# Transformer layer with retention, stick-breaking attention and routed experts

A Trainium2 kernel in raw Bass, and a series of changes to it. Each change is traced through the code, then its result is given.

The kernel runs one layer over 1024 tokens: an input projection with four retention heads, eight stick-breaking attention heads worked off in 96 units, an output projection with residual, and a loop over expert blocks of 168 tokens. Each engine has its own program in one block, and named counting semaphores order every hand-over between engines. The input and output projections are made from an upper and a lower part of each operand, and all matrix products sum in eight PSUM banks. Four large SBUF regions are used again from phase to phase, and expert weights, slabs and per-unit tiles rotate through slots inside them. Sync, ScalarE and Pool queues issue the DMAs, among them the gathers and accumulating scatters of the expert blocks.

## The inputs

The reference program's inputs, by name, type and shape:

~~~text
x: float32 [1, 1024, 1024]
attn_norm_g: float32 [1, 1024]
w_in: float32 [1, 1024, 3584]
ret_norm_g: float32 [1, 4, 128]
sb_q_norm_g: float32 [1, 64]
sb_k_norm_g: float32 [1, 64]
w_out: float32 [1, 1024, 1024]
ffn_norm_g: float32 [1, 1024]
w_router: float32 [1, 1024, 32]
b_router: float32 [1, 32]
w_gate_up: float32 [1, 32, 1024, 2048]
b_gate_up: float32 [1, 32, 2048]
w_down: float32 [1, 32, 1024, 1024]
b_down: float32 [1, 32, 1024]
~~~

## The kernel

This version passes the check below. Parts that the changes do not touch are left out, as marked.

~~~python
from contextlib import ExitStack
import numpy as np
import concourse.bass as bass
from concourse import mybir
F32 = mybir.dt.float32
U32 = mybir.dt.uint32
I32 = mybir.dt.int32
BF16 = mybir.dt.bfloat16
F32R = mybir.dt.float32r
ALU = mybir.AluOpType
ACT = mybir.ActivationFunctionType
X = mybir.AxisListType.X
P = 128
S = 1024
D = 1024
NT = S // P
KD = D // P
RH = 4
SH = 8
HD = 64
NIN = 3584
CH = 512
SL = 256
HT = NT // 2
NE = 32
CAP = 168
HC = CAP // 2
TOPK = 4
NB1 = -(-S // CAP) - 1
NX = TOPK * S // CAP + 1
NI = NE + NX
WIDTHS = (*range(128, CAP, 4), CAP)
IT_STEPS = 18
EPS = 1e-6
BIG = 1.0e30
GLIM = 7.0
GALPHA = 1.702
C_ID, C_NU, C_NO, C_MB, C_BO, C_LS, C_ON, C_CA = (P * i for i in range(8))
C_IO = 8 * P
C_I32 = C_IO + CAP
C_TID = C_I32 + NE
C_TIL = C_TID + NT
C_GV = C_TIL + NT
C_GO = C_GV + NT * RH
C_TH = C_GO + NT * RH
C_IX = C_TH + NB1
C_N = C_IX + NX
V_AG, V_FG, V_RG, V_SQ, V_SK, V_N = 0, 8, 16, 20, 21, 22
# ... lines 49 to 76 left out
def layer(nc, x, attn_norm_g, w_in, ret_norm_g, sb_q_norm_g, sb_k_norm_g, w_out, ffn_norm_g,
          w_router, b_router, w_gate_up, b_gate_up, w_down, b_down, consts, rope, out):
    with ExitStack() as ctx:
        ctx.enter_context(nc.allow_non_contiguous_dma(reason="small vectors"))
        ctx.enter_context(nc.allow_low_precision(reason="sums of zeros and ones, exact in bfloat16"))
        def sb(name, shape, dt=F32):
            return ctx.enter_context(nc.sbuf_tensor(name, shape, dt))
        def sem(name):
            return ctx.enter_context(nc.semaphore(name))
        with nc.sbuf_tensor("ring_r", [P, 24576], F32R) as ring_r, nc.sbuf_tensor("hx_r", [P, 8192], F32R) as hx_r, \
                nc.sbuf_tensor("mix_r", [P, 8192], F32R) as mix_r, nc.sbuf_tensor("work_r", [P, 9728], F32R) as work_r:
# ... lines 88 to 94 left out
        bank = [ctx.enter_context(nc.psum_tensor(f"bank{i}", [P, 512], F32)) for i in range(8)]
        xn_dram = nc.dram_tensor("xn_scratch", [S, D], F32, kind="Internal").ap()
# ... lines 97 to 112 left out
        def region(t, at, *shape):
            n = int(np.prod(shape))
            v = t[:, at:at + n]
            if len(shape) == 1:
                return v
            names = "abcd"[:len(shape)]
            return v.rearrange(f"p ({' '.join(names)}) -> p {' '.join(names)}",
                               **{k: s for k, s in zip(names, shape)})
# ... lines 121 to 229 left out
        z_ln = sem("z_ln")
        z_sp = sem("z_sp")
        z_const = sem("z_const")
        z_hi = sem("z_hi")
        z_lo = sem("z_lo")
        z_zero = sem("z_zero")
        z_later = sem("z_later")
        z_cum = sem("z_cum")
        z_w = sem("z_w")
        z_pv = sem("z_pv")
        z_out = sem("z_out")
        xr_in = [sem(f"xr_in{i}") for i in range(2)]
        rt_in = sem("rt_in")
        es_hi = sem("es_hi")
        es_lo = sem("es_lo")
        e_prj = sem("e_prj")
        e_x2 = sem("e_x2")
        e_sq = sem("e_sq")
# ... lines 248 to 265 left out
        bias_ok = sem("bias_ok")
        gu_in = [sem(f"gu_in{c}") for c in range(4)]
        dn_in = [sem(f"dn_in{c}") for c in range(2)]
        l_hot = sem("l_hot")
# ... lines 270 to 281 left out
        m_gs = sem("m_gs")
        m_hid = sem("m_hid")
        m_dn = sem("m_dn")
        m_y = sem("m_y")
        m_ytr = sem("m_ytr")
        m_yo = sem("m_yo")
        sc_done = sem("sc_done")
        block = ctx.enter_context(nc.Block())
        T_CHUNKS = (0, 1, 3, 4, 5)
        NSLAB = 2 * 7 * CH // SL
        groups = []
        for slab in range(NSLAB):
            th, c = slab // (NSLAB // 2), slab % (NSLAB // 2) // 2
            for s in range(2 if c in T_CHUNKS else HT):
                groups.append(dict(th=th, c=c, slab=slab, s=s, row=2 * (slab % 2) + s))
        NG = len(groups)
        end_of = {u["slab"]: g + 1 for g, u in enumerate(groups)}
        SPLIT = {g: u["slab"] + 1 for g, u in enumerate(groups)
                 if u["slab"] + 1 < NSLAB and u["s"] == (0 if u["c"] in T_CHUNKS else 1)}
        QK = [g for g, u in enumerate(groups) if u["c"] in (4, 5)]
        NORM = {g: HT + g for g in range(HT)}
        TURN = {g + 1: HT + g for g in range(HT)}
        RSTEP = {NG // 2 * th + g: (th, t) for th in range(2) for t, g in enumerate((21, 23, 25, 27, 30, 33))}
        def chunk_at(th, t):
            return HT * th + t if 0 <= t < HT else None
        units, chains = [], []
        for pair in range(SH // 2):
            for th in (1, 0):
                top = 4 * th + 3
                chains += [(2 * pair, th), (2 * pair + 1, th)]
                for b in range(top, -1, -1):
                    t0 = max(b * P, th * CH)
                    for par in range(2):
                        units.append(dict(h=2 * pair + par, th=th, b=b, par=par, t0=t0, o0=t0 - th * CH,
                                          diag=b * P >= th * CH, first=b == top, last=b == 0,
                                          step=top - b, chain=len(chains) - 2 + par))
        NU = len(units)
        def split_parts():
            def tile(i, k):
                at = (slice(None), slice(k, k + 4), slice(i * P, (i + 1) * P))
                return mixT[at], mix_hi[at], mix_lo[at]
            yield tile(0, 0)
            for nh in range(2):
                for k in range(KD):
                    at = (slice(None), k, slice(nh * CH, (nh + 1) * CH))
                    yield wo[at], wo_hi[at], wo_lo[at]
                    if nh == 0 and k == 0:
                        yield tile(0, 4)
            for i in range(1, NT):
                for k in (0, 4):
                    yield tile(i, k)
        PAIR = NU // (SH // 2)
# ... lines 334 to 372 left out
        b_rows = region(work, 4096, 3072)[0:NE]
        gu_ring = region(ring, 0, KD, 2048)
        dn_ring = region(ring, 16384, KD, D)
        xr = x[0].rearrange("(i p) d -> i p d", p=P)
# ... lines 377 to 380 left out
        rope_r = rope.rearrange("p (a h n) -> h p a n", a=2, h=2)
        gu_r = w_gate_up[0].rearrange("e (k p) (c n) -> e c p k n", p=P, n=512)
        dn_r = w_down[0].rearrange("e (k p) (c n) -> e c p k n", p=P, n=512)
        @block.sync
        def _(sp_eng):
            e = sp_eng
            def load_vectors():
                e.dma_start(vec_rows[V_AG:V_AG + 8], attn_norm_g[0].rearrange("(k p) -> k p", p=P)).then_inc(vec_in, 16)
                e.dma_start(vec_rows[V_FG:V_FG + 8], ffn_norm_g[0].rearrange("(k p) -> k p", p=P)).then_inc(vec_in, 16)
                e.dma_start(vec_rows[V_RG:V_RG + 4], ret_norm_g[0]).then_inc(vec_in, 16)
                for r, g in ((V_SQ, sb_q_norm_g), (V_SK, sb_k_norm_g)):
                    for h in range(2):
                        e.dma_start(vec_rows[r:r + 1, h * HD:(h + 1) * HD], g).then_inc(vec_in, 16)
            def load_slab(j):
                if j >= 2:
                    e.wait_ge(prj, end_of[j - 2])
                e.dma_start(w_raw[j % 2], win_r[j % (NSLAB // 2)]).then_inc(win_in[j % 2], 16)
# ... lines 398 to 403 left out
                if i == HT - 1:
                    load_slab(0)
                    e.dma_start(rope_t, rope_r[0]).then_inc(rope_in, 16)
                    load_slab(1)
            for j in range(2, NSLAB):
                load_slab(j)
                if j == 8:
                    e.wait_ge(rope_ok, 2 * RH)
                    e.dma_start(rope_t, rope_r[1]).then_inc(rope_in, 16)
            e.wait_ge(prj, NG)
            e.dma_start(wo, w_out[0].rearrange("(k p) n -> p k n", p=P)).then_inc(wo_in, 16)
            e.wait_ge(z_pv, NU)
            for c in range(2):
                e.dma_start(dn_ring[:, :, c * 512:(c + 1) * 512], dn_r[0, c]).then_inc(dn_in[c], 16)
            for i in range(NT):
                if i == NT - 1:
                    e.wait_ge(e_prj, 2 * NT)
                    for c in range(4):
                        e.dma_start(gu_ring[:, :, c * 512:(c + 1) * 512], gu_r[0, c]).then_inc(gu_in[c], 16)
                e.wait_ge(e_x2, 2 * i + 2)
                e.dma_start(outr[i], x2[:, i % 2]).then_inc(e_st[i % 2], 16)
                e.wait_ge(e_norm, i + 1)
                e.dma_start(xnr[i], xn2[:, i % 2]).then_inc(e_st[i % 2], 16)
            def load_expert(n, x_e):
                for c in range(4):
                    e.wait_ge(m_gu, n * 8 + (2 * c - 6))
                    e.dma_start(gu_ring[:, :, c * 512:(c + 1) * 512], gu_r[x_e, c]).then_inc(gu_in[c], 16)
                for c in range(2):
                    e.wait_ge(m_dn, n * 8 + (4 * c - 4))
                    e.dma_start(dn_ring[:, :, c * 512:(c + 1) * 512], dn_r[x_e, c]).then_inc(dn_in[c], 16)
            with e.Fori(1, NE) as n:
                load_expert(n, n)
            e.wait_ge(it_step, IT_STEPS)
            more = e.value_load(it_i[0:1, 1, NI - 1:NI], min_val=0, max_val=NX - 1)
            with e.If(more > 0):
                with e.Fori(NE, more + NE) as n:
                    load_expert(n, e.value_load(it_i[0:1, 0, bass.ds(n, 1)], min_val=0, max_val=NE - 1))
        @block.gpsimd
        def _(e):
# ... lines 443 to 448 left out
                    e.tensor_tensor(dst, dst, prj_tmp[:, q % 2], ALU.add).then_inc(rope_ok, 1)
                for c in range(HT * th, HT * (th + 1)):
                    e.wait_ge(r_inv, c + 1)
                    ob = o_buf[:, c % 2].rearrange("p (h n) -> p h n", h=RH)
                    rs = ret_ss[:, 2 + c % 2, :]
                    e.tensor_tensor(ob, ob, rs.unsqueeze(2).to_broadcast([P, RH, P]), ALU.mult).then_inc(r_norm, 1)
            e.wait_ge(r_mix, NT)
            e.wait_ge(prj_free, NG)
            for n, u in enumerate(units):
                lt = later[:, u["par"]]
                rng = slice(u["o0"], CH)
                if u["first"]:
                    if u["chain"] >= 2:
                        last = [m for m, w in enumerate(units) if w["chain"] == u["chain"] - 2][-1]
                        e.wait_ge(z_cum, last + 1)
                        e.wait_ge(z_later, last + 1)
                    e.memset(lt, 0.0).then_inc(z_zero, 1)
                    e.wait_ge(z_zero, u["chain"] + 1)
                elif n >= 2:
                    e.wait_ge(z_later, n - 1)
                    e.wait_ge(z_cum, n - 1)
                e.wait_ge(z_sp, n + 1)
                k = u["step"]
                e.tensor_tensor(lt[:, (k + 1) % 2, rng], lt[:, k % 2, rng], sp[:, n % 3, rng], ALU.add)\
                    .then_inc(z_later, 1)
            def gather():
                for h in range(2):
                    e.indirect_dma_start(out=xg[:, h], out_offset=None, in_=xn_dram,
                                         in_offset=bass.IndirectOffsetOnAxis(ap=idx[:, h:h + 1], axis=0)).then_inc(g_in, 16)
            e.wait_ge(e_log, NT)
# ... lines 479 to 483 left out
            e.wait_ge(e_st[1], 128)
            e.wait_ge(e_prj, 16)
            gather()
            def add_rows(n):
                e.wait_ge(sc_done, n * 32 + 16)
                e.wait_ge(m_yo, n * 4 + 4)
                e.sem_inc(pool_go, 1)
                for h in range(2):
                    e.indirect_dma_start(out=out_rows, in_=yo[:, h], in_offset=None, compute_op=ALU.add,
                                         out_offset=bass.IndirectOffsetOnAxis(ap=idx_sc[:, h:h + 1], axis=0)).then_inc(sc_done, 16)
            def block_dmas(n):
                add_rows(n)
                e.wait_ge(l_ok, n + 2)
                e.wait_ge(g_tr, n * 3 + 3)
                e.sem_inc(pool_go, 1)
                gather()
# ... lines 500 to 514 left out
        def _(e):
            e.dma_start(cst[:, :], consts).then_inc(const_in, 16)
            def square(i):
                e.wait_ge(xt_in[i % HT], 16 * (i // HT + 1))
                if i:
                    e.wait_ge(a_sq, i)
                e.activation(square_dump, x_in[i % HT], ACT.Square, accum_out=ssq[:, i:i + 1]).then_inc(a_sq, 1)
                e.wait_ge(a_ms, i + 1)
                e.activation(ms[:, i:i + 1], ms[:, i:i + 1], ACT.Sqrt).then_inc(a_root, 1)
            def upper_slab(j):
                e.wait_ge(win_in[j % 2], 16 * (j // 2 + 1))
                e.activation(w_hi[j % 2], w_raw[j % 2], ACT.Copy).then_inc(ws_hi, 1)
            def upper_tokens(th):
                e.wait_ge(a_hx, NT * (th + 1))
                if th:
                    e.wait_ge(prj, NG // 2)
                for k in range(0, KD, 2):
                    e.activation(x_hi[:, k:k + 2], x_raw[:, k:k + 2], ACT.Copy).then_inc(xs_hi, 1)
# ... lines 533 to 535 left out
            upper_tokens(0)
            for g, u in enumerate(groups):
                th, c = u["th"], u["c"]
                if g == NG // 2:
# ... lines 540 to 557 left out
                if g - 1 in QK:
# ... lines 559 to 562 left out
                    if q == 0:
                        e.wait_ge(eps_ok, 1)
                    e.activation(prj_std, bank[3][:, :], ACT.Ln, scale=1.0 / HD, bias=eps).then_inc(qk_ln, 1)
                    e.wait_ge(qk_ln, q + 1)
                    e.activation(prj_std, prj_std, ACT.Exp, scale=-0.5).then_inc(qk_inv, 1)
# ... lines 568 to 571 left out
                if g in RSTEP:
                    th, t = RSTEP[g]
                    c = chunk_at(th, t - 1)
                    if c is not None:
                        e.wait_ge(r_acc, c + 1)
                        e.activation(state, bank[7][:, :], ACT.Copy).then_inc(r_state, 1)
# ... lines 578 to 589 left out
                    c = chunk_at(th, t)
                    if c is not None:
                        e.wait_ge(r_ktr, c + 1)
                        if c >= 2:
                            e.wait_ge(r_acc, c - 1)
                        e.activation(k_tok[:, c % 2], bank[4][:, :], ACT.Copy).then_inc(r_k, 1)
            def soft_plus(n):
                u = units[n]
                rng = slice(u["o0"], CH)
                e.wait_ge(z_ok, n + 1)
                if n >= 3:
                    e.wait_ge(z_sp, n - 2)
                e.activation(soft[:, n % 3, rng], bank[n % 4][:, rng], ACT.Abs).then_inc(z_abs, 1)
                e.wait_ge(z_abs, n + 1)
                e.activation(soft[:, n % 3, rng], soft[:, n % 3, rng], ACT.Exp, scale=-1.0).then_inc(z_exp, 1)
                e.wait_ge(z_exp, n + 1)
                e.activation(soft[:, n % 3, rng], soft[:, n % 3, rng], ACT.Ln, bias=1.0).then_inc(z_ln, 1)
            def weights(n):
                u = units[n]
                rng = slice(u["o0"], CH)
                e.wait_ge(z_cum, n + 1)
                if n >= 3:
                    e.wait_ge(z_pv, n - 2)
                e.activation(wgt[:, n % 3, rng], bank[n % 4][:, rng], ACT.Exp).then_inc(z_w, 1)
            e.wait_ge(r_mix, NT)
            e.preload_act_table_set("natural_log_exp_and_others")
            for n in range(NU + 2):
                if n < NU:
                    soft_plus(n)
                if n >= 2:
                    weights(n - 2)
            e.wait_ge(z_pv, NU)
            e.wait_ge(z_lo, NU)
            e.wait_ge(z_later, NU)
            for i in range(2):
                e.dma_start(x_re[:, i], xr[i]).then_inc(xr_in[i], 16)
            e.wait_ge(wo_in, 16)
            e.wait_ge(z_out, 16)
            for raw, upper, _lower in split_parts():
                e.activation(upper, raw, ACT.Copy).then_inc(es_hi, 1)
# ... lines 630 to 649 left out
            def weigh_rows(n):
                e.wait_ge(sc_done, n * 32 + 16)
                for h in range(2):
                    for q in range(2):
                        m = 2 * h + q
                        e.wait_ge(m_ytr, n * 4 + (m + 1))
                        e.activation(yo[:, h, q * 512:(q + 1) * 512], bank[4 + m][0:HC, :], ACT.Copy,
                                     scale=w_sc[:, h:h + 1]).then_inc(m_yo, 1)
            def block_act(n):
                for f in range(KD):
                    e.wait_ge(m_gate, n * 8 + (f + 1))
                    e.wait_ge(m_gs, n * 8 + (f + 1))
                    e.activation(sg[:, f % 2], g1[:, f % 2], ACT.Sigmoid, scale=GALPHA).then_inc(m_sig, 1)
                    if f == 0:
                        weigh_rows(n)
# ... lines 665 to 672 left out
        def _(e):
# ... lines 674 to 687 left out
            def project(g):
# ... lines 689 to 693 left out
                for k in range(KD):
                    if g in (0, NG // 2) and k % 2 == 0:
                        e.wait_ge(xs_lo, 4 * u["th"] + k // 2 + 1)
                    for xs, ws in ((x_hi, w_hi), (x_lo, w_hi), (x_hi, w_lo)):
# ... lines 698 to 701 left out
                        mm = e.matmul(dst, lhs, rhs, start=k == 0 and (xs is x_hi and ws is w_hi),
                                      stop=k == KD - 1 and ws is w_lo)
                mm.then_inc(prj, 1)
            def head_sums(q):
                e.wait_ge(qk_sq, q + 1)
                if q:
                    e.wait_ge(qk_ln, q)
                e.matmul(bank[3][:, :], block_ones, prj_tmp[:, q % 2], start=True, stop=True).then_inc(qk_sum, 1)
            def retention(th, t):
                c = chunk_at(th, t - 2)
                if c is not None:
                    e.wait_ge(r_norm, c + 1)
                    e.wait_ge(r_k, HT * th + min(t, HT))
# ... lines 715 to 717 left out
                c = chunk_at(th, t - 1)
                if c is not None:
                    i = c % HT
                    e.wait_ge(r_mask, c + 1)
# ... lines 722 to 725 left out
                    for h in range(RH):
                        o = bank[6][:, h * P:(h + 1) * P]
                        mm = e.matmul(o, s_msk[:, c % 2, h * P:(h + 1) * P], rv[:, i, h * P:(h + 1) * P],
                                      start=True, stop=c == 0)
                        if c:
                            mm = e.matmul(o, rqT[:, h, i * P:(i + 1) * P], state[:, h * P:(h + 1) * P],
                                          start=False, stop=True)
                    mm.then_inc(r_out, 1)
                    for h in range(RH):
                        mm = e.matmul(bank[7][:, h * P:(h + 1) * P], k_tok[:, c % 2, h * P:(h + 1) * P],
                                      rv[:, i, h * P:(h + 1) * P], start=c == 0 and h == 0, stop=True,
                                      skip_group_check=True)
                    mm.then_inc(r_acc, 1)
                c = chunk_at(th, t)
                if c is not None:
                    if t == 0:
                        e.wait_ge(rope_ok, 2 * RH * (th + 1))
# ... lines 743 to 745 left out
                    for h in range(RH):
                        mm = e.matmul(bank[5][:, h * P:(h + 1) * P], rkT[:, h, t * P:(t + 1) * P],
                                      rqT[:, h, t * P:(t + 1) * P], start=True, stop=True)
                    mm.then_inc(r_score, 1)
                    back = HT * th + max(0, t - 1)
                    if back:
                        e.wait_ge(r_mix, back)
                    if c:
                        e.wait_ge(r_k, c)
                    if th == 0 and t == 0:
                        e.wait_ge(a_hx, 2 * NT)
                    for h in range(RH):
# ... lines 758 to 769 left out
            def score_unit(n):
                u = units[n]
                pr = slice(HD * (u["h"] % 2), HD * (u["h"] % 2) + HD)
                if n >= 4:
                    e.wait_ge(z_w, n - 3)
                b, par = u["h"] // 2 % 2, u["par"]
                e.wait_ge(z_st, 10 * (u["h"] // 2 + 1))
                keys, queries = slice(u["b"] * P, (u["b"] + 1) * P), slice(u["t0"], (u["th"] + 1) * CH)
                e.matmul(bank[n % 4][:, u["o0"]:CH], k_st[b][:, par, keys], q_st[b][:, par, queries],
                         start=True, stop=False, skip_group_check=True)
                mm = e.matmul(bank[n % 4][:, u["o0"]:CH], k_st[b][pr, par, keys], q_low[b][pr, queries],
                              start=False, stop=False, skip_group_check=True)
                if u["diag"]:
                    mm = e.matmul(bank[n % 4][:, u["o0"]:u["o0"] + P], ident_r, mask_r, start=False,
                                  stop=False, skip_group_check=True)
                mm.then_inc(z_ok, 1)
            def cumulate(n):
                u = units[n]
                cols = slice(u["o0"], CH)
                if not u["first"]:
                    e.wait_ge(z_sp, n + 1)
                    e.wait_ge(z_later, n - 1)
                    e.matmul(bank[n % 4][:, cols], neg_ones, later[:, u["par"], u["step"] % 2, cols],
                             start=False, stop=False, skip_group_check=True)
                e.wait_ge(z_hi, n + 1)
                e.matmul(bank[n % 4][:, cols], neg_upper_r, sp_hi[:, n % 3, cols], start=False,
                         stop=False, skip_group_check=True)
                e.wait_ge(z_lo, n + 1)
                e.matmul(bank[n % 4][:, cols], neg_upper_r, sp_lo[:, n % 3, cols], start=False,
                         stop=True, skip_group_check=True).then_inc(z_cum, 1)
            def values(n):
                u = units[n]
                pr = slice(HD * (u["h"] % 2), HD * (u["h"] % 2) + HD)
                e.wait_ge(z_w, n + 1)
                if u["first"] and u["chain"] >= 4:
                    e.wait_ge(z_out, u["chain"] - 3)
                e.matmul(bank[4 + u["chain"] % 4][pr, u["o0"]:CH], sv[:, u["b"], u["h"] * HD:(u["h"] + 1) * HD],
                         wgt[:, n % 3, u["o0"]:CH], start=u["first"], stop=u["last"],
                         skip_group_check=True).then_inc(z_pv, 1)
            e.wait_ge(prj_free, NG)
            e.wait_ge(r_mix, NT)
            e.wait_ge(r_state, NT)
            e.wait_ge(z_const, 3)
            for n in range(-2, NU + 2):
                if 0 <= n + 2 < NU:
                    score_unit(n + 2)
                if n >= 2:
                    values(n - 2)
                if 0 <= n < NU:
                    cumulate(n)
            e.wait_ge(wo_in, 16)
            e.wait_ge(z_out, 16)
            e.wait_ge(rt_in, 32)
            def out_proj(i):
                for nh in range(2):
                    g = 2 * i + nh
                    if g >= 4:
                        e.wait_ge(e_x2, g - 3)
                    for k in range(KD):
                        if i == 0:
                            e.wait_ge(es_lo, 10 + k + 1 if nh else (2 if k == 0 else k + 3))
                        elif nh == 0 and k == 0:
                            e.wait_ge(es_lo, 18 + 2 * i)
                        tokens, cols = slice(i * P, (i + 1) * P), slice(nh * CH, (nh + 1) * CH)
                        e.matmul(bank[g % 4][:, :], mix_hi[:, k, tokens], wo_hi[:, k, cols], start=k == 0, stop=False)
                        e.matmul(bank[g % 4][:, :], mix_lo[:, k, tokens], wo_hi[:, k, cols], start=False, stop=False)
                        mm = e.matmul(bank[g % 4][:, :], mix_hi[:, k, tokens], wo_lo[:, k, cols], start=False,
                                      stop=k == KD - 1)
                    mm.then_inc(e_prj, 1)
            def turn(i):
                e.wait_ge(e_norm, i + 1)
                for hf in range(2):
                    if i:
                        e.wait_ge(e_xf, 2 * i - 1 + hf)
                    for q in range(4):
                        k = 4 * hf + q
                        mm = e.transpose(bank[4 + hf][:, q * P:(q + 1) * P], xn2[:, i % 2, k * P:(k + 1) * P], ident)
                    mm.then_inc(e_tr, 1)
            def route(i):
                e.wait_ge(e_xf, 2 * i + 2)
                if i:
                    e.wait_ge(e_logb, 6 * i - 5)
                for k in range(KD):
                    mm = e.matmul(bank[6][:, 0:NE], xfT[:, i % 2, k, :], wr[:, k, :], start=k == 0, stop=k == KD - 1)
                mm.then_inc(e_log, 1)
# ... lines 855 to 862 left out
            e.wait_ge(e_logb, 6 * NT)
            e.matmul(bank[2][:, 0:NT * NE], before_b, f_m.rearrange("p i e -> p (i e)"), start=True, stop=False,
                     skip_group_check=True)
            for j in range(NT - 1):
                n = NT - 1 - j
                mm = e.matmul(bank[2][:, (j + 1) * NE:NT * NE].rearrange("p (i e) -> p i e", e=NE), ones_b,
                              f_m[:, j:j + 1, :].to_broadcast([P, n, NE]), start=False, stop=j == NT - 2,
                              skip_group_check=True)
            for j in range(NT):
                mm = e.matmul(bank[3][:, 0:NE], ones_b, f_m[:, j, :], start=j == 0, stop=j == NT - 1)
            mm.then_inc(f_rank, 1)
            def token_list():
                for h in range(2):
                    for i in range(NT):
                        mm = e.matmul(bank[7][0:HC, 5 * h:5 * h + 5], hot[:, i, h * HC:(h + 1) * HC], tw_s[:, i, :],
                                      start=i == 0, stop=i == NT - 1)
                mm.then_inc(l_sum, 1)
            def turn_tokens():
                for k in range(KD):
                    for h in range(2):
                        at = (k % 3) * CAP + h * HC
                        mm = e.transpose(bank[4 + k // 3][:, at:at + HC], xg[:, h, k * P:(k + 1) * P],
                                         cst[0:HC, C_ID:C_ID + HC])
                    if k in (2, 5, 7):
                        mm.then_inc(g_tr, 1)
# ... lines 888 to 902 left out
            def turn_rows(n):
                e.wait_ge(m_y, n * 8 + 2)
                e.wait_ge(l_ok, n + 1)
                for h in range(2):
                    for q in range(2):
                        for r in range(4):
                            mm = e.transpose(bank[4 + 2 * h + q][0:HC, r * P:(r + 1) * P],
                                             yT[:, 4 * q + r, h * HC:(h + 1) * HC], ident)
                        mm.then_inc(m_ytr, 1)
            def block_matmuls(n, w):
                e.wait_ge(g_xT, n * 3 + 3)
                for f in range(KD):
                    if f % 2 == 0:
                        e.wait_ge(gu_in[f // 2], n * 16 + 16)
                    e.wait_ge(m_up, n * 8 + (f + 1))
                    for part in range(2):
                        for k in range(KD):
                            mm = e.matmul(bank[f % 2][:, part * CAP:part * CAP + w],
                                          gu_ring[:, k, f * 256 + part:(f + 1) * 256:2], xT[:, k, 0:w],
                                          start=k == 0, stop=k == KD - 1)
                    mm.then_inc(m_gu, 1)
                    if f == 0:
                        turn_rows(n)
                    if f == 5:
                        e.wait_ge(l_hot, n + 2)
                        e.wait_ge(m_yo, n * 4 + 4)
                        token_list()
                def down(j, k):
                    return e.matmul(bank[2 + j % 2][:, 0:w], dn_ring[:, k, j * P:(j + 1) * P], hid[:, k, 0:w],
                                    start=k == 0, stop=k == KD - 1)
                e.wait_ge(dn_in[0], n * 16 + 16)
                e.wait_ge(m_hid, n * 8 + 9)
                e.wait_ge(m_y, n * 8 + 1)
                for k in range(KD - 1):
                    down(0, k)
                e.wait_ge(m_y, n * 8 + 2)
                for k in range(KD // 2):
                    down(1, k)
                e.wait_ge(m_hid, n * 8 + 10)
                down(0, KD - 1).then_inc(m_dn, 1)
                for k in range(KD // 2, KD):
                    mm = down(1, k)
                mm.then_inc(m_dn, 1)
                for j in range(2, KD):
                    if j == 4:
                        e.wait_ge(dn_in[1], n * 16 + 16)
                    e.wait_ge(m_y, n * 8 + (j + 1))
                    for k in range(KD):
                        mm = down(j, k)
                    mm.then_inc(m_dn, 1)
                    if j == 5:
                        e.wait_ge(g_in, n * 32 + 64)
                        e.wait_ge(m_yo, n * 4 + 4)
                        turn_tokens()
            def block_pe(n):
                tokens = e.value_load(it_i[0:1, 1, bass.ds(n, 1)], min_val=-S, max_val=S)
                def choose(widths):
                    if len(widths) == 1:
                        block_matmuls(n, widths[0])
                        return
                    half = len(widths) // 2
                    with e.If(tokens <= widths[half - 1]):
                        choose(widths[:half])
# ... lines 966 to 977 left out
        def _(e):
            def normalise(i):
                e.wait_ge(a_sq, i + 1)
                e.tensor_scalar(ms[:, i:i + 1], ssq[:, i:i + 1], 1.0 / D, EPS, ALU.mult, ALU.add).then_inc(a_ms, 1)
                e.wait_ge(a_root, i + 1)
                e.reciprocal(rstd[:, i:i + 1], ms[:, i:i + 1]).then_inc(a_inv, 1)
                e.wait_ge(a_inv, i + 1)
                if i >= 2:
                    e.wait_ge(a_tr, 2 * i - 2)
                e.tensor_scalar(x_norm[i % 2], x_in[i % HT], rstd[:, i:i + 1], None, ALU.mult).then_inc(a_norm, 1)
            def to_raw(i):
                if i >= HT:
                    e.wait_ge(xs_lo, KD // 2)
                for hf in range(2):
                    e.wait_ge(a_tr, 2 * i + hf + 1)
                    g = vecs[:, V_AG + 4 * hf:V_AG + 4 * hf + 4]
                    e.tensor_tensor(x_raw[:, 4 * hf:4 * hf + 4, (i % HT) * P:(i % HT + 1) * P],
                                    bank[4 + (2 * i + hf) % 4][:, :].rearrange("p (k t) -> p k t", t=P),
                                    g.unsqueeze(2).to_broadcast([P, 4, P]), ALU.mult).then_inc(a_hx, 1)
            def lower_slab(j):
                e.wait_ge(ws_hi, j + 1)
                e.tensor_tensor(w_lo[j % 2], w_raw[j % 2], w_hi[j % 2].bitcast(F32), ALU.subtract).then_inc(ws_lo, 1)
            def lower_tokens(th):
                for q in range(KD // 2):
                    e.wait_ge(xs_hi, KD // 2 * th + q + 1)
                    e.tensor_tensor(x_lo[:, 2 * q:2 * q + 2], x_raw[:, 2 * q:2 * q + 2],
                                    x_hi[:, 2 * q:2 * q + 2].bitcast(F32), ALU.subtract).then_inc(xs_lo, 1)
# ... lines 1005 to 1008 left out
            e.wait_ge(vec_ok, 1)
            e.tensor_scalar(sbq_g, vecs[:, V_SQ:V_SQ + 1], HD ** -0.5, None, ALU.mult).then_inc(vec_ok, 1)
            for i in range(1, HT):
                normalise(i)
# ... lines 1013 to 1016 left out
            def qk_norm(q):
                u = groups[QK[q]]
                c, th = u["c"], u["th"]
                dst = (sqT if c == 4 else skT)[:, u["row"], th * CH:(th + 1) * CH]
                gv = sbq_g if c == 4 else vecs[:, V_SK:V_SK + 1]
                e.wait_ge(qk_inv, q + 1)
                e.scalar_tensor_tensor(dst, bank[QK[q] % 3][:, :], gv, prj_std, ALU.mult, ALU.mult).then_inc(prj_free, 1)
            def retention(th, t):
                c = chunk_at(th, t - 1)
                if c is not None:
                    e.wait_ge(r_out, c + 1)
                    if c >= 2:
# ... lines 1029 to 1052 left out
            def pair_step(p, j):
                b = p % 2
                q, k, low = sqT[:, p, :], skT[:, p, :], q_low[b]
                ks, qs = k_st[b], q_st[b]
                one, two = slice(0, HD), slice(HD, P)
                dst, src, upper = (
                    (ks[one, 0], k[one], None), (ks[two, 1], k[two], None),
                    (qs[one, 0], q[one], None), (qs[two, 1], q[two], None),
                    (qs[two, 0], q[one], None), (qs[one, 1], q[two], None),
                    (ks[two, 0], k[one], ks[one, 0]), (ks[one, 1], k[two], ks[two, 1]),
                    (low[one], q[one], qs[one, 0]), (low[two], q[two], qs[two, 1]))[j]
                if upper is None:
                    e.tensor_copy(dst, src).then_inc(z_st, 1)
                else:
                    e.wait_ge(z_st, 10 * p + 4)
                    e.tensor_tensor(dst, src, upper.bitcast(F32), ALU.subtract).then_inc(z_st, 1)
            for g, u in enumerate(groups):
                th, c, s = u["th"], u["c"], u["s"]
                src = bank[g % 3][:, :]
# ... lines 1072 to 1103 left out
                if c == 6:
                    e.wait_ge(prj, g + 1)
                    at = SL * (u["slab"] % 2)
                    e.tensor_copy(sv[:, HT * th + s, at:at + SL], src[:, 0:SL]).then_inc(prj_free, 1)
                if g in SPLIT:
                    lower_slab(SPLIT[g])
# ... lines 1110 to 1120 left out
            def softplus(n):
                u = units[n]
                rng = slice(u["o0"], CH)
                e.wait_ge(z_ln, n + 1)
                if n >= 3:
                    e.wait_ge(z_lo, n - 2)
                    e.wait_ge(z_later, n - 2)
                e.scalar_tensor_tensor(sp[:, n % 3, rng], bank[n % 4][:, rng], 0.0, soft[:, n % 3, rng],
                                       ALU.max, ALU.add).then_inc(z_sp, 1)
            def chain_out(n):
                u = units[n]
                pr = slice(HD * (u["h"] % 2), HD * (u["h"] % 2) + HD)
                e.wait_ge(z_pv, n + 1)
                e.tensor_copy(mixT[pr, RH + u["h"] // 2, u["th"] * CH:(u["th"] + 1) * CH],
                              bank[4 + u["chain"] % 4][pr, :]).then_inc(z_out, 1)
            def parts(n):
                rng = slice(units[n]["o0"], CH)
                e.wait_ge(z_sp, n + 1)
                if n >= 3:
                    e.wait_ge(z_cum, n - 2)
                e.tensor_copy(sp_hi[:, n % 3, rng], sp[:, n % 3, rng]).then_inc(z_hi, 1)
                e.wait_ge(z_hi, n + 1)
                e.tensor_tensor(sp_lo[:, n % 3, rng], sp[:, n % 3, rng], sp_hi[:, n % 3, rng].bitcast(F32),
                                ALU.subtract).then_inc(z_lo, 1)
            e.tensor_copy(neg_upper_r, neg_upper).then_inc(z_const, 1)
            e.tensor_copy(ident_r, ident).then_inc(z_const, 1)
            e.tensor_copy(mask_r, mask_bias).then_inc(z_const, 1)
            for n in range(NU + 4):
                if n < NU:
                    softplus(n)
                    parts(n)
                    p, j = n // PAIR + 1, n % PAIR - 3
                    if p < SH // 2 and 0 <= j < 20 and j % 2 == 0:
                        if j == 0 and p >= 2:
                            e.wait_ge(z_ok, PAIR * (p - 1))
                        pair_step(p, j // 2)
                if n >= 4 and units[n - 4]["last"]:
                    chain_out(n - 4)
            e.wait_ge(z_later, NU)
            def residual(i):
                e.wait_ge(xr_in[i % 2], 16 * (i // 2 + 1))
# ... lines 1162 to 1164 left out
                for nh in range(2):
                    g = 2 * i + nh
                    e.wait_ge(e_prj, g + 1)
                    e.tensor_tensor(x2[:, i % 2, nh * CH:(nh + 1) * CH], bank[g % 4][:, :],
                                    x_re[:, i % 2, nh * CH:(nh + 1) * CH], ALU.add).then_inc(e_x2, 1)
# ... lines 1170 to 1173 left out
            def scaled(i):
                for hf in range(2):
                    e.wait_ge(e_tr, 2 * i + hf + 1)
                    if i >= 2:
                        e.wait_ge(e_log, i - 1)
                    g = vecs[:, V_FG + 4 * hf:V_FG + 4 * hf + 4]
                    e.tensor_tensor(xfT[:, i % 2, 4 * hf:4 * hf + 4, :],
                                    bank[4 + hf][:, :].rearrange("p (k t) -> p k t", t=P),
                                    g.unsqueeze(2).to_broadcast([P, 4, P]), ALU.mult).then_inc(e_xf, 1)
# ... lines 1183 to 1200 left out
            def split(upto):
                for raw, upper, lower in list(split_parts())[done[0]:upto]:
                    done[0] += 1
                    e.wait_ge(es_hi, done[0])
                    e.tensor_tensor(lower, raw, upper.bitcast(F32), ALU.subtract).then_inc(es_lo, 1)
# ... lines 1206 to 1214 left out
            count = [0]
            def step(ins):
                count[0] += 1
                ins.then_inc(f_step, 1)
                e.wait_ge(f_step, count[0])
# ... lines 1220 to 1253 left out
            def list_out(n):
                sums = bank[7][0:HC, 0:10].rearrange("p (h c) -> p h c", c=5)
                e.tensor_reduce(l_raw, sums[:, :, 0:2], X, ALU.add).then_inc(l_id, 1)
                e.tensor_reduce(wsel, sums[:, :, 2:5], X, ALU.add)
                e.wait_ge(l_id, n + 1)
                e.tensor_copy(idx, l_raw).then_inc(l_ok, 1)
            def tokens_out(m):
                n = 3 if m < 2 else 2
                g = vecs[:, V_FG + 3 * m:V_FG + 3 * m + n]
                e.tensor_tensor(xT[:, 3 * m:3 * m + n, :], bank[4 + m][:, 0:n * CAP].rearrange("p (k t) -> p k t", t=CAP),
                                g.unsqueeze(2).to_broadcast([P, n, CAP]), ALU.mult).then_inc(g_xT, 1)
            built = [0]
            def table(ins):
                built[0] += 1
                ins.then_inc(it_step, 1)
                e.wait_ge(it_step, built[0])
# ... lines 1270 to 1280 left out
            e.memset(w_sc, 0.0)
            e.memset(yT, 0.0).then_inc(m_y, 2)
            e.wait_ge(bias_tr, 1)
            for m in range(2):
# ... lines 1285 to 1318 left out
            def block_dve(n, x_e):
                e.wait_ge(m_y, n * 8 + 2)
                e.tensor_copy(be, btab[:, bass.ds(x_e, 1), :].rearrange("p o j -> p (o j)")).then_inc(m_bias, 1)
                e.wait_ge(m_bias, n + 1)
                for f in range(KD):
                    b = f % 2
                    e.wait_ge(m_gu, n * 8 + (f + 1))
                    e.wait_ge(m_hid, n * 8 + (f + 1))
                    e.tensor_scalar(g1[:, b], bank[b][:, 0:CAP], be[:, f:f + 1], GLIM, ALU.add, ALU.min)\
                        .then_inc(m_gate, 1)
# ... lines 1329 to 1334 left out
                    e.scalar_tensor_tensor(hid[:, f, :], u1[:, b], 1.0 - GLIM, gs[:, b], ALU.max, ALU.mult)\
                        .then_inc(m_hid, 1)
                    if f == 2:
                        e.wait_ge(l_sum, n + 1)
# ... lines 1339 to 1349 left out
                for j in range(KD):
                    e.wait_ge(m_dn, n * 8 + (j + 1))
                    e.tensor_scalar(yT[:, j, :], bank[2 + j % 2][:, 0:CAP], be[:, 16 + j:17 + j], None, ALU.add)\
                        .then_inc(m_y, 1)
                    if j == 6:
                        for m in range(3):
# ... lines 1356 to 1363 left out
_INS = ["x", "attn_norm_g", "w_in", "ret_norm_g", "sb_q_norm_g", "sb_k_norm_g", "w_out", "ffn_norm_g",
        "w_router", "b_router", "w_gate_up", "b_gate_up", "w_down", "b_down"]
def kernel(**inputs):
# ... lines 1367 to 1371 left out
    args = [nc.dram_tensor(n, a.shape, mybir.dt.from_np(a.dtype), kind="ExternalInput").ap() for n, a in arrays.items()]
    args.append(nc.dram_tensor("out_x", (1, S, D), F32, kind="ExternalOutput").ap())
# ... lines 1374 to 1377 left out
~~~

## The check

Each version is built for the chip and then run in the instruction-level simulator with its race detector on. The run must end, and the outputs must be finite and agree with the reference within bounds. A version can fail by a data race (a PSUM bank conflict among them), a semaphore race, a deadlock, NaN or inf, wrong values, a read of memory that it has not written, or a refusal by the build. The simulator fills memory that was never written with NaN and refuses most reads of bytes that still belong to an earlier tile.

## Change 1, to the kernel above

~~~diff
--- before.py
+++ after.py
@@ -304,17 +304,22 @@
         RSTEP = {NG // 2 * th + g: (th, t) for th in range(2) for t, g in enumerate((21, 23, 25, 27, 30, 33))}
         def chunk_at(th, t):
             return HT * th + t if 0 <= t < HT else None
-        units, chains = [], []
-        for pair in range(SH // 2):
-            for th in (1, 0):
+        streams = [[], []]
+        for h in range(SH):
+            for th in ((1, 0), (0, 1))[h % 2]:
                 top = 4 * th + 3
-                chains += [(2 * pair, th), (2 * pair + 1, th)]
                 for b in range(top, -1, -1):
                     t0 = max(b * P, th * CH)
-                    for par in range(2):
-                        units.append(dict(h=2 * pair + par, th=th, b=b, par=par, t0=t0, o0=t0 - th * CH,
-                                          diag=b * P >= th * CH, first=b == top, last=b == 0,
-                                          step=top - b, chain=len(chains) - 2 + par))
+                    streams[h % 2].append(dict(h=h, th=th, b=b, par=h % 2, t0=t0, o0=t0 - th * CH,
+                                               diag=b * P >= th * CH, first=b == top, last=b == 0,
+                                               step=top - b, chain=2 * (h // 2) + (th == h % 2)))
+        units = [u for two in zip(*streams) for u in two]
+        def of_chain(par, chain, end):
+            return next(n for n, u in enumerate(units) if (u["par"], u["chain"]) == (par, chain) and u[end])
+        def nth(n, end):
+            return sum(u[end] for u in units[:n + 1])
+        def out_bank(u):
+            return bank[4 + u["par"] + 2 * (u["chain"] % 2)]
         NU = len(units)
         def split_parts():
             def tile(i, k):
@@ -416,14 +421,13 @@
             for c in range(2):
                 e.dma_start(dn_ring[:, :, c * 512:(c + 1) * 512], dn_r[0, c]).then_inc(dn_in[c], 16)
             for i in range(NT):
-                if i == NT - 1:
-                    e.wait_ge(e_prj, 2 * NT)
-                    for c in range(4):
-                        e.dma_start(gu_ring[:, :, c * 512:(c + 1) * 512], gu_r[0, c]).then_inc(gu_in[c], 16)
                 e.wait_ge(e_x2, 2 * i + 2)
                 e.dma_start(outr[i], x2[:, i % 2]).then_inc(e_st[i % 2], 16)
                 e.wait_ge(e_norm, i + 1)
                 e.dma_start(xnr[i], xn2[:, i % 2]).then_inc(e_st[i % 2], 16)
+            e.wait_ge(e_prj, 2 * NT)
+            for c in range(4):
+                e.dma_start(gu_ring[:, :, c * 512:(c + 1) * 512], gu_r[0, c]).then_inc(gu_in[c], 16)
             def load_expert(n, x_e):
                 for c in range(4):
                     e.wait_ge(m_gu, n * 8 + (2 * c - 6))
@@ -458,12 +462,12 @@
                 lt = later[:, u["par"]]
                 rng = slice(u["o0"], CH)
                 if u["first"]:
-                    if u["chain"] >= 2:
-                        last = [m for m, w in enumerate(units) if w["chain"] == u["chain"] - 2][-1]
+                    if u["chain"]:
+                        last = of_chain(u["par"], u["chain"] - 1, "last")
                         e.wait_ge(z_cum, last + 1)
                         e.wait_ge(z_later, last + 1)
                     e.memset(lt, 0.0).then_inc(z_zero, 1)
-                    e.wait_ge(z_zero, u["chain"] + 1)
+                    e.wait_ge(z_zero, nth(n, "first"))
                 elif n >= 2:
                     e.wait_ge(z_later, n - 1)
                     e.wait_ge(z_cum, n - 1)
~~~

This change rebuilds `units` from two interleaved head streams with chains numbered per parity, adapts the `later` waits, and moves expert 0's `gu_ring` load after the store loop. Two things are to be checked: whether `values` and `chain_out` keep each chain's sums intact in `bank[4 + u["chain"] % 4]`, and whether the memset of `later` follows every access by that parity's previous chain.

`values(n)` writes partitions `pr`, 0-63 for even heads and 64-127 for odd ones. Chain c of both parities shares a bank but no quadrant, and by the Trainium skill's PSUM page `start` clears only the written quadrants and accesses in different quadrants do not collide. Within a parity, chain 4 returns to chain 0's bank. Its `z_out` wait asks for 1, which parity 1's chain 0 (last unit 7) supplies, while parity 0's chain 0 ends at unit 14. The order comes from `z_lo`: `values(48)` follows `cumulate(48)`, which waited for 49, and on DVE's strict FIFO queue `parts(48)` stands behind `chain_out(14)` of iteration 18. Every such reuse lies at least 34 units apart.

Units alternate in parity, so a chain starting at unit n follows its predecessor's last unit n - 2. Pool then waits for `z_cum` and `z_later` at n - 1: the matmul reading `later` and the last add are both over before the memset. `nth(n, "first")` counts the memsets through this one. The moved load still follows `e_prj`, and no store waits for `gu_in`.

Verdict: it passes the check.

Result: the version passed the check.

## Change 2, on top of change 1

~~~diff
--- before.py
+++ after.py
@@ -805,9 +805,9 @@
                 u = units[n]
                 pr = slice(HD * (u["h"] % 2), HD * (u["h"] % 2) + HD)
                 e.wait_ge(z_w, n + 1)
-                if u["first"] and u["chain"] >= 4:
-                    e.wait_ge(z_out, u["chain"] - 3)
-                e.matmul(bank[4 + u["chain"] % 4][pr, u["o0"]:CH], sv[:, u["b"], u["h"] * HD:(u["h"] + 1) * HD],
+                if u["first"] and u["chain"] >= 2:
+                    e.wait_ge(z_out, nth(of_chain(u["par"], u["chain"] - 2, "last"), "last"))
+                e.matmul(out_bank(u)[pr, u["o0"]:CH], sv[:, u["b"], u["h"] * HD:(u["h"] + 1) * HD],
                          wgt[:, n % 3, u["o0"]:CH], start=u["first"], stop=u["last"],
                          skip_group_check=True).then_inc(z_pv, 1)
             e.wait_ge(prj_free, NG)
@@ -1136,7 +1136,7 @@
                 pr = slice(HD * (u["h"] % 2), HD * (u["h"] % 2) + HD)
                 e.wait_ge(z_pv, n + 1)
                 e.tensor_copy(mixT[pr, RH + u["h"] // 2, u["th"] * CH:(u["th"] + 1) * CH],
-                              bank[4 + u["chain"] % 4][pr, :]).then_inc(z_out, 1)
+                              out_bank(u)[pr, :]).then_inc(z_out, 1)
             def parts(n):
                 rng = slice(units[n]["o0"], CH)
                 e.wait_ge(z_sp, n + 1)
~~~

This change makes `values` and `chain_out` take their PSUM bank from `out_bank(u)` and makes a chain's first matmul wait for the same parity's chain two earlier. Two things are to be checked: whether the `nth(...)` count on `z_out` is reached exactly when that earlier chain's `chain_out` has finished, and whether no two chains live at once share an `out_bank` region.

DVE calls `chain_out` in unit order, once per unit with `last`, and each call raises `z_out` by one. The last units run 7, 14, 22, 23, 31 and on, so `nth(L, "last")` is the rank of L in that list. Parity 0's chain 2 starts at unit 24 and waits for unit 14, count 2. Parity 1's chain 2 starts at unit 25 and waits for unit 7, count 1; its chain 3, at unit 33, waits for unit 23, count 4. Each count arrives with the awaited read's completion. The chain in between has at least four units, so a start at unit m waits for a unit no later than m - 10, whose `chain_out` DVE reaches by iteration m - 6 and whose `values` PE issued by iteration m - 8.

`out_bank` gives parity 0 banks 4 and 6 and parity 1 banks 5 and 7, by `chain % 2`. Consecutive chains of a parity therefore differ in bank, and the parities never meet. Chain c + 2 is the next to return to chain c's bank, behind the wait just counted. `chain_out` reads through the same function, after `z_pv` reaches n + 1.

Verdict: it passes the check.

Result: the version passed the check.

## Change 3, on top of change 1

~~~diff
--- before.py
+++ after.py
@@ -421,13 +421,14 @@
             for c in range(2):
                 e.dma_start(dn_ring[:, :, c * 512:(c + 1) * 512], dn_r[0, c]).then_inc(dn_in[c], 16)
             for i in range(NT):
+                if i == NT - 1:
+                    e.wait_ge(e_prj, 2 * NT)
+                    for c in range(4):
+                        e.dma_start(gu_ring[:, :, c * 512:(c + 1) * 512], gu_r[0, c]).then_inc(gu_in[c], 16)
                 e.wait_ge(e_x2, 2 * i + 2)
                 e.dma_start(outr[i], x2[:, i % 2]).then_inc(e_st[i % 2], 16)
                 e.wait_ge(e_norm, i + 1)
                 e.dma_start(xnr[i], xn2[:, i % 2]).then_inc(e_st[i % 2], 16)
-            e.wait_ge(e_prj, 2 * NT)
-            for c in range(4):
-                e.dma_start(gu_ring[:, :, c * 512:(c + 1) * 512], gu_r[0, c]).then_inc(gu_in[c], 16)
             def load_expert(n, x_e):
                 for c in range(4):
                     e.wait_ge(m_gu, n * 8 + (2 * c - 6))
~~~

This change moves expert 0's four `gu_ring` loads and their `e_prj` wait from after the store loop to the start of its last iteration. Two things are to be checked: whether `e_prj` can reach `2 * NT` before the last `outr` and `xnr` stores are issued, and whether the bytes under `gu_ring` have no remaining reader or writer once that wait passes.

`e_prj` rises twice per `out_proj(i)`, so 16 needs `out_proj(7)`. Its two halves, g = 14 and 15, wait for `e_x2` at 11 and 12, the residual of tile 5. Sync has issued both stores of tiles 0 to 6 before it meets this wait at `i == NT - 1`. The stores still behind it empty slot 1 of `x2` and `xn2` for tile 7; only a tile 9 would refill that slot, and NT is 8. Pool's `e_st[1]` wait for 128 does need them, but it gates the gather, whose rows PE uses after `out_proj`. The count therefore reaches 16 without those stores, and they then wait only for `e_x2` 16 and `e_norm` 8.

`e_prj` is attached to the last matmul of each sum, and matmuls finish in program order, so at 16 every operand of `out_proj` has been read. `out_proj(7)` waited for `es_lo` 18 + 14 = 32. `split_parts` yields 2 + 16 + 14 = 32 parts, and each subtraction followed its `es_hi`, so ScalarE and DVE have finished with those bytes too. Expert 0's load finds those operands dead, and it stands where the kernel above, which passes, issues it.

Verdict: it passes the check.

Result: the version passed the check.
